# A change to a kernel

A Trainium2 kernel in raw Bass. Each change is traced through the code before it is run; then its result is given, and at the end why.

## The inputs

From the reference program:

~~~python
D_MODEL = 1024
BATCH = 1
SEQ = 256
DEPTH = 2
PL_DIM = 256
N_EVEN = (DEPTH + 1) // 2
N_ODD = DEPTH // 2
CONV_A_WIDTH = D_MODEL
CONV_A_KERNEL = 3
GDN_HEADS = 8
GDN_HEAD_DIM = 128
GDN_WIDTH = GDN_HEADS * GDN_HEAD_DIM
GDN_CONV_KERNEL = 4
GDN_CHUNK = 64
HGRN_HEAD_DIM = 128
HGRN_WIDTH = 2 * D_MODEL
HGRN_HEADS = HGRN_WIDTH // HGRN_HEAD_DIM
HGRN_CHUNK = 32
EVEN_IN = 4 * CONV_A_WIDTH + 4 * GDN_WIDTH + 2 * GDN_HEADS
EVEN_MIX = CONV_A_WIDTH + GDN_WIDTH
ODD_IN = 4 * HGRN_WIDTH
ODD_MIX = HGRN_WIDTH
DEEPNORM_ALPHA = (2.0 * DEPTH) ** 0.25
DEEPNORM_BETA = (8.0 * DEPTH) ** -0.25
NORM_EPS = 1e-5
DEPTH_2 = 1
HEAD_DIM = 64
N_HEADS = D_MODEL // HEAD_DIM
ML_HEADS = N_HEADS // 4
FOX_HEADS = (N_HEADS - ML_HEADS) // 2
MOBA_HEADS = N_HEADS - ML_HEADS - FOX_HEADS
FOX_W = FOX_HEADS * HEAD_DIM
ML_W = ML_HEADS * HEAD_DIM
MOBA_W = MOBA_HEADS * HEAD_DIM
Q_BLOCK = 128
ML_CHUNK = 64
ML_CONV = 4
MOBA_BLOCK = 256
MOBA_TOPK = 3
ALIBI_MAX = 8.0
EPS = 1e-6
def setup_inputs(seed=0):
    out = dict(first_inputs(seed))
    for name, value in second_inputs(seed + 1).items():
        if name != "x":
            out[name + "_2"] = value
    return out
def setup_inputs(seed=0):
    import zlib
    import numpy as np
    out = dict(_drawn_inputs(seed))
    spreads = {}
    factors = {'a_log': 2.791,
     'gdn_norm_g': 8.0,
     'lower_bounds': 8.0,
     'hgrn_norm_g': 8.0,
     'b_ada_2': 6.011,
     'norm1_g_2': 8.0,
     'norm2_g_2': 8.0,
     'fox_f_bias_2': 8.0,
     'fox_q_g_2': 8.0,
     'fox_k_g_2': 8.0,
     'ml_conv_b_2': 189.711,
     'ml_i_bias_2': 200.0,
     'ml_f_bias_2': 64.0,
     'ml_h_g_2': 58.32,
     'moba_q_g_2': 8.0,
     'moba_k_g_2': 8.0}
    for name, (base, spread) in spreads.items():
        noise = np.random.default_rng([zlib.crc32(name.encode()), seed]).standard_normal(out[name].shape)
        drawn = base * np.exp(spread * noise) if base else spread * noise
        out[name] = __import__('jax').numpy.asarray(drawn.astype(out[name].dtype))
    for name, factor in factors.items():
        out[name] = (out[name] * factor).astype(out[name].dtype)
    return out
~~~

## The kernel

This version passes the check below. Parts that the changes do not touch are left out, as marked.

~~~python
import math
from contextlib import ExitStack
import numpy as np
import concourse.bass as bass
from concourse import mybir
F32 = mybir.dt.float32
F32R = mybir.dt.float32r
U32 = mybir.dt.uint32
ALU = mybir.AluOpType
ACT = mybir.ActivationFunctionType
AX = mybir.AxisListType
P = 128
T = 256
NT = T // P
D = 1024
# ... lines 16 to 23 left out
HGRN_GROUPS = 4
# ... lines 25 to 30 left out
FOX, ML, MOBA = 6, 4, 6
HD = 64
# ... lines 33 to 48 left out
QT = {"fq": 0, "fk": 3, "mq": 6, "mk": 8, "mo": 10, "bq": 12, "bk": 15}
N_QT = 18
# ... lines 51 to 62 left out
    def __init__(self, kind, args, engines, banks, slabs, readers, opens, read_in=None, half=None):
        self.kind, self.args, self.engines, self.banks = kind, args, engines, banks
        self.slabs, self.readers, self.opens = slabs, readers, opens
        self.name = (kind,) + args
        self.read_in = read_in or self.name
# ... lines 68 to 70 left out
def plan(stage):
    script, slabs = [], []
    ring, open_banks, rows = [4, 5, 6, 7], {}, []
    def step(kind, *args, on, banks=(), slab=(), readers=None, opens=True, read_in=None, half=None):
        at = []
        for s in slab:
            if s not in slabs:
                slabs.append(s)
            at.append(slabs.index(s))
        if readers is None:
            readers = "".join(e for e in on if e in "SV")
        script.append(Step(kind, args, on, tuple(banks), at, readers, opens, read_in, half))
# ... lines 83 to 89 left out
        banks = (bank(),)
# ... lines 91 to 95 left out
    def unit_tokens(kind, *args, on, slab, parts, part, readers=None, halves=True, first="T"):
# ... lines 97 to 100 left out
        last = part == parts - 1
        banks, slab = open_banks[args], (slab + (part,),)
        if halves:
            step("first", kind, *args, part, on=first if last else "T", banks=banks, slab=slab, readers="",
                 opens=part == 0, half=0)
# ... lines 106 to 121 left out
    def pair(name, g, on, readers=None):
# ... lines 123 to 131 left out
    def ada(i):
# ... lines 133 to 161 left out
    def rms(i):
# ... lines 163 to 195 left out
        return pair(name, g, on="TVS", readers="V")
    def gdn(g):
# ... lines 198 to 212 left out
        out += [later(step, "gv", g, 0, on="TS", banks=(0,)),
                later(step, "gs", g, on="TS", banks=(1,)),
                later(step, "gks", g, on="TV", banks=(2,)),
                later(step, "gv", g, 1, on="TS", banks=(3,)),
                later(step, "go", g, on="T", banks=(0, 1), readers="S", read_in=("gq", g, pieces(g, 2)[-1][0]))]
        out += [later(step, "gq", g, p, on="S") for p, _ in pieces(g, 2)]
        out += [later(step, "gz", g, on="V")]
        out += [later(step, "gr", g, p, on="TSV", banks=[2 + i for i in pairs], readers="V") for p, pairs in pieces(g, 2)]
        return out
    def norm_k(g):
        return later(step, "norm", "k", g, on="TSV", banks=(0, 1), readers="V")
    for u in conv("k", 0) + conv("v", 0):
        u()
    step("ba", on="TV", banks=(0,))
    norm_k(0)()
    step("ba1", on="SV")
    conv("q", 0)[0]()
    step("ba2", on="SV")
    conv("q", 0)[1]()
    a = []
    for hf in range(2):
        for p in range(2):
            a += [later(unit, name, hf, p, on=on, slab=(name, hf, p))
                  for name, on in (("ah", "TS"), ("ac", "TV"), ("az", "TS"), ("ab", "TV"))]
    interleave(chain=gdn(0), fill=pair("zb", 0, "TS") + conv("k", 1) + conv("v", 1) + [norm_k(1)] + conv("q", 1) + a[:8])
    interleave(chain=gdn(1), fill=a[8:12] + pair("zb", 1, "TS") + a[12:])
    step("wg", on="V")
    step("c1", on="SV")
    step("xl", on="S")
# ... lines 242 to 244 left out
    def hgrn(g):
        out = []
        for i in range(NL):
            out.append((later(step, "hm", g, i, on="T", banks=(0, 1) if i % 2 else (2, 3), readers="V",
                              read_in=("hp", g, i)), 1.0))
            out.append((later(step, "hy", g, i + 1, on="V"), 0.0))
            if i:
                out.append((later(step, "hp", g, i - 1, on="V"), 0.0))
        more = g + 1 < HGRN_GROUPS
        out += [(later(step, "hp", g, NL - 1, on="V"), 0.0)]
        out += [(later(step, "hc", g, on="TS", banks=(2,)), 0.7),
                (later(step, "ho", g, on="T", banks=(0, 1), readers="S",
                       read_in=("hq", g, pieces(g, HGRN_GROUPS)[-1][0])), 1.0)]
        out += [(later(step, "hq", g, p, on="S"), 0.0) for p, _ in pieces(g, HGRN_GROUPS)]
        out += [(later(step, "hz", g, on="V"), 0.0)]
        if more:
            out += start(g + 1)
        out += [(later(step, "hr", g, p, on="TSV", banks=[2 + i for i in pairs], readers="V"), 1.0)
                for p, pairs in pieces(g, HGRN_GROUPS)]
        return out
    def start(g):
        return [(later(step, "hd", g, on="TV", banks=(0, 1)), 1.0),
                (later(step, "hy", g, 0, on="V"), 0.0)]
    def gates(g):
        return pair("f", g, "TSV", readers="S") if g < HGRN_GROUPS else []
    def queries(g):
        return pair("q1", g, "TS") if g < HGRN_GROUPS else []
    def values(g):
        return token_pair("i", g, on="TS", readers="S")
# ... lines 274 to 280 left out
    step("lb", on="VS")
    step("lb2", on="V")
    for u in gates(0) + queries(0):
        u()
    interleave([(lambda: None, 1.0)] + start(0), values(0))
    for g in range(HGRN_GROUPS):
        last = g == HGRN_GROUPS - 1
        interleave(chain=hgrn(g), fill=gates(g + 1) + pair("z1", g, "TS") + queries(g + 1)
                   + (ada(3) + early_out if last else values(g + 1)))
# ... lines 290 to 292 left out
    def feat(j):
        if j in (3, 4):
            unit("feat", j, on="TVS", slab=("feat", j), readers="V")
        else:
            unit("feat", j, on="TS", slab=("feat", j))
    def root(i, b):
        step("qn", i, b, on="TSV", banks=(b,), readers="V")
    step("mod", 0, on="V")
    rms(0)
    ada(9)[0]()
    quarters(4)
    ada(4)[0]()
    step("wg2", on="V")
    unit("gates", 0, on="TV")
    unit("gates", 1, on="TV")
    feat(8)
    step("ga", on="VS")
    feat(0)
    step("gb", on="VS")
    root(1, 2)
    feat(1)
    step("gd", on="V")
    root(0, 0)
    step("gsp", on="GV")
    feat(2)
    root(0, 1)
    step("gcol", on="TV", banks=(3,))
    feat(3)
    root(0, 2)
    feat(4)
    step("grow", 0, on="TV", banks=(0, 1, 2))
    feat(5)
    step("grow", 1, on="TV", banks=(0, 1))
    feat(6)
    step("gm", on="VS")
    feat(7)
    root(1, 0)
    values2 = sum([token_pair("val", n, on="TS", readers="S") for n in range(2)], [])
# ... lines 331 to 334 left out
    step("mb", on="V")
    ada(5)[0]()
    for n in range(HEADS + 2):
# ... lines 338 to 351 stand in the diff
    end_row()
    while ring[0] != 4:
        bank()
    for n in range(2):
        unit_tokens("out2", n, on="TV", slab=("out2", n), parts=2, part=0, halves=False)
    by_tokens(*[("out2", n, 1, 2) for n in range(2)], on="TV", readers="V")
    end_row()
    step("mod", 1, on="V")
    rms(1)
    ada(10)[0]()
    quarters(5)
    ada(11)[0]()
    end_row()
    for j in range(FF):
        unit("ff", j, on="TSV", slab=("ff", j), halves=False)
    for n in range(2):
        for k in range(6):
            unit_tokens("down", n, on="TV", slab=("down", n), parts=6, part=k, readers="V", halves=k == 5, first="TV")
# ... lines 370 to 384 left out
gr:1:1 pl:0:0 out:0:1:2 first:out:0:0:3 first:out:0:1:3 out:0:0:3 out:0:1:3 xt:0:0:0 pl:0:1 ada:0:0 ada:0:1 xt:0:0:1
xt:0:1:0 ada:1:0 ada:1:1 adat:0 xt:0:1:1 first:gate:0:0:0 first:gate:0:0:1 gate:0:0:0 gate:0:0:1 first:gate:0:1:0
adat:1 xt:1:1 first:gate:0:1:1 gate:0:1:0 xt:1:0 gate:0:1:1 ada:2:0 ada:2:1 first:f:0:0 xt:1:3 xt:1:2 adat:2
# ... lines 388 to 394 left out
ada:3:0 hm:3:2 first:z1:3:1 hm:3:3 z1:3:1 hm:3:4 ada:3:1 hm:3:5 adat:3 out:1:0:0 hm:3:6 out:1:1:0 hc:3 out:1:0:1 ho:3
out:1:1:1 hr:3:1 hr:3:0 out:1:0:2 pl:1:0 out:1:1:2 first:out:1:1:3 first:out:1:0:3 out:1:0:3 out:1:1:3 xt:2:0:0 pl:1:1
ada:8:0 ada:8:1 xt:2:0:1 xt:2:1:0 xt:2:1:1 ada:6:0 ada:6:1 adat:8 first:gate:1:0:0 first:gate:1:0:1 gate:1:0:0
# ... lines 398 to 408 stand in the diff
first:down:1:5 down:1:5
"""
ORDER_S = """
# ... lines 412 to 419 left out
split:39:39 gq:1:0 gq:1:1 gr:1:0 gr:1:1 pl:0:0 lna:0:0 xt:0:0:0 lna:0:1 pl:0:1 split:40:45 xt:0:0:1 ada:0:1 xt:0:1:0
split:41:46 ada:1:1 split:42:47 xt:0:1:1 first:gate:0:0:1 split:43:48 gate:0:0:1 first:gate:0:1:1 split:44:51 xt:1:0
xt:1:1 gate:0:1:1 split:45:52 ada:2:1 split:46:53 xt:1:3 xt:1:2 f:0:0 split:47:54 f:0:1 split:48:55 q1:0:0 split:49:56
# ... lines 423 to 427 left out
ada:3:1 split:79:88 split:80:89 hc:3 split:81:90 hq:3:1 hq:3:0 split:82:91 hr:3:0 split:83:92 hr:3:1 pl:1:0 lna:1:0
lna:1:1 xt:2:0:0 pl:1:1 split:84:98 xt:2:1:0 xt:2:0:1 ada:8:1 split:85:99 ada:6:1 xt:2:1:1 split:86:100
first:gate:1:0:1 rms:0:0:0 split:87:101 gate:1:0:1 first:gate:1:1:1 rms:0:1:0 rms:0:0:1 gate:1:1:1 rms:0:1:1 ada:7:1
xt:4:0 xt:4:2 ada:9:1 xt:4:3 xt:4:1 split:88:108 ada:4:1 split:89:109 ga gb split:90:110 feat:8 split:91:111 qn:1:2
feat:0 split:92:112 qn:0:0 feat:1 qn:0:1 split:93:113 feat:2 qn:0:2 split:95:115 split:94:114 feat:3 split:96:116
# ... lines 433 to 439 stand in the diff
split:120:146 ff:13 split:121:147 ff:14 split:122:148 ff:16 split:123:149 ff:15 split:124:150 ff:17 split:125:151
ff:18 split:126:152 ff:19 split:127:153 ff:20 ff:21 split:128:154 split:129:155 split:130:156 split:131:157
split:132:158 split:133:159 split:134:160 split:136:162 split:135:161 split:137:163 split:138:164
# ... lines 443 to 456 left out
lnb:0:1:0 split:40:45 lnb:0:1:1 split:41:46 xt:0:0:1 xt:0:1:0 split:42:47 adat:0 xt:0:1:1 first:gate:0:0:1 split:43:48
gate:0:0:1 adat:1 first:gate:0:1:1 split:44:51 xtl:1:0 xtl:1:1 gate:0:1:1 split:45:52 xtl:1:3 xtl:1:2 split:46:53
f:0:0 f:0:1 split:47:54 adat:2 split:48:55 split:49:56 split:50:57 hy:0:0 hd:0 hy:0:1 hy:0:2 hp:0:0 split:51:58 hp:0:1
# ... lines 460 to 465 left out
hp:3:2 hy:3:3 split:76:85 hy:3:4 hp:3:3 hy:3:5 hy:3:6 hp:3:5 hp:3:4 split:77:86 adat:3 split:78:87 hy:3:7 split:79:88
hp:3:6 hz:3 split:80:89 split:81:90 hr:3:0 split:82:91 split:83:92 mod:0 hr:3:1 first:out:1:1:3 first:out:1:0:3
lna:1:0 lnb:1:0:0 out:1:0:3 out:1:1:3 lna:1:1 lnb:1:0:1 lnb:1:1:0 lnb:1:1:1 split:84:98 xt:2:0:0 xt:2:0:1 split:85:99
adat:8 wg2 xt:2:1:0 xt:2:1:1 split:86:100 first:gate:1:0:1 split:87:101 gate:1:0:1 adat:6 first:gate:1:1:1 rmsb:0:0
gate:1:1:1 rmsb:0:1 xt:4:3 xt:4:1 adat:7 xtl:4:2 xtl:4:0 xtl:4:3 xtl:4:1 adat:9 split:88:108 gates:0 split:89:109
gates:1 ga gb split:90:110 gd split:91:111 qn:1:2 gcol gsp qn:0:0 split:92:112 qn:0:1 split:93:113 qn:0:2 split:95:115
# ... lines 472 to 478 stand in the diff
ff:7 split:116:142 split:115:141 split:117:143 ff:8 ff:9 split:118:144 split:119:145 ff:11 ff:10 split:120:146
split:121:147 ff:12 split:122:148 ff:13 ff:14 split:123:149 ff:15 ff:16 split:124:150 split:125:151 ff:17
split:126:152 ff:18 split:127:153 ff:19 ff:20 split:128:154 split:129:155 split:130:156 split:131:157 ff:21
# ... lines 482 to 489 left out
def in_order(script, slabs):
    halved = [i for i, name in enumerate(slabs) if name[0] not in WHOLE]
    splits = [Step("split", (k, i), "SV", (), [], "", True) for k, i in enumerate(halved)]
    splits.append(Step("split_top", (), "SV", (), [], "", True))
    steps = {s.name: s for s in script + splits}
    text = {"T": ORDER_T, "S": ORDER_S, "V": ORDER_V, "G": ORDER_G}
# ... lines 496 to 500 left out
STAGE = 2
def build(nc, wst, x_in, xt_in, pt_in, wba, wga, cst_in, msk_in, vec_in, lnrow, out):
# ... lines 503 to 512 left out
    with ctx:
        def sem(name):
            return ctx.enter_context(nc.semaphore(name))
        tensor_done, scalar_done, vector_done = sem("tensor_done"), sem("scalar_done"), sem("vector_done")
        gpsimd_done = sem("gpsimd_done")
        done = {"T": tensor_done, "S": scalar_done, "V": vector_done, "G": gpsimd_done}
# ... lines 519 to 527 left out
        def tensor_at(*name):
            return count("T", name)
        def scalar_at(*name):
            return count("S", name)
        def vector_at(*name):
            return count("V", name)
# ... lines 534 to 604 left out
        PS = ctx.enter_context(nc.psum_tensor("PS", [P, 8, SLAB], F32))
# ... lines 606 to 637 left out
        HK, HQ = A1.take(2 * HG, T), A1.take(2 * HG, T)
# ... lines 639 to 648 left out
        Q2 = A2.take(N_QT, T)
# ... lines 650 to 665 left out
        SC, PTT = sc[:, 0], sc[:, 1]
        AY = Arena("values", y_at + 8 * T * 4, 8 * T)
        V2 = AY.take(NT, D)
# ... lines 669 to 690 left out
        def bank_of(*name):
            return script[where[name]].banks[0]
# ... lines 693 to 696 left out
        def head(h):
            fam, i = ("f", h) if h < FOX else ("m", h - FOX) if h < FOX + ML else ("b", h - FOX - ML)
            return QT[fam + "q"] + i // 2, QT[fam + "k"] + i // 2, (h % 2) * HD, h * HD, h // 2
# ... lines 700 to 708 left out
        block = ctx.enter_context(nc.Block())
        @block.sync
        def _(sp):
# ... lines 712 to 714 left out
                    sp.wait_ge(tensor_done, counts["T"][script[last_use[before]].name])
# ... lines 716 to 740 left out
        def _(pe):
            def mm(o, lhsT, rhs, start=True, stop=True):
                return pe.matmul(o, lhsT, rhs, start=start, stop=stop)
            def claim(step):
                n = where[step.name]
                for b in step.banks if step.opens else ():
                    before = [s for s in script[:n] if b in s.banks]
                    if before:
                        for r in before[-1].readers or "":
                            pe.wait_ge(done[r], count(r, before[-1].read_in))
# ... lines 751 to 840 left out
            def odd(ap, i):
                return ap.rearrange("p (b s) -> p b s", s=2 * LEVELS[i])[:, :, LEVELS[i]:2 * LEVELS[i]]
# ... lines 843 to 856 left out
            def t_gu(step, g, i, c):
# ... lines 858 to 865 left out
                for h in range(HG):
                    m = c * HG + h
                    for b in range(2):
                        r = slice(b * HD, (b + 1) * HD)
                        last = mm(odd(PS[r, 2 + c, h * P:(h + 1) * P], i), XI[:, m, r], odd(PM[:, m, :], i))
# ... lines 871 to 968 left out
            def t_adat(step, i):
                pe.wait_ge(scalar_done, scalar_at("ada", i, 1))
# ... lines 971 to 976 left out
            def t_hd(step, g):
# ... lines 978 to 980 left out
                for c in range(NT):
                    for h in range(HG):
                        s = slice(c * P, (c + 1) * P)
                        last = mm(PS[:, c, h * P:(h + 1) * P], HK[:, g % 2 * HG + h, s], HQ[:, g % 2 * HG + h, s])
                last.then_inc(tensor_done, 1)
            def t_hm(step, g, i):
                pe.wait_ge(vector_done, vector_at("hy", g, i))
# ... lines 988 to 994 stand in the diff
                for h in range(HG):
                    m = g % 2 * HG + h
                    last = mm(PS[:, 2, h * P:(h + 1) * P], HK[:, m, 0:P], HQ[:, m, P:T])
                last.then_inc(tensor_done, 1)
            def t_ho(step, g):
# ... lines 1000 to 1003 left out
                for h in range(HG):
                    s = slice(h * P, (h + 1) * P)
# ... lines 1006 to 1031 left out
            def t_qn(step, i, b):
                pe.wait_ge(scalar_done, scalar_at("feat", 6 * i + b))
# ... lines 1034 to 1039 left out
            def t_grow(step, part):
# ... lines 1041 to 1043 left out
                for b, pr in enumerate(pairs):
                    for a in range(2):
                        j = 2 * pr + a
                        o = a * T
                        mm(PS[:, b, o:o + P], ONES[:], GSP[0][:, j, :])
                        tot = NLS[:, 0, gate_of(j):gate_of(j) + 1].to_broadcast([P, P])
# ... lines 1050 to 1079 stand in the diff
            def t_out2(step, n, part):
                pe.wait_ge(vector_done, vector_at("mln"))
                pe.wait_ge(vector_done, vector_at("pv", FOX - 1 if part == 0 else HEADS - 1))
                tokens(step, part, y_tile, KC).then_inc(tensor_done, 1)
# ... lines 1084 to 1089 left out
                parts[kind](step, *args)
            parts = {"first": t_first, "ba": t_ba, "k": unit2, "q": unit2, "v": unit2, "zb": unit2, "ah": unit2, "ac": unit2,
                     "az": unit2, "ab": unit2, "gc": t_gc, "norm": t_norm, "vtr": t_vtr, "gk": t_gk, "gkk": t_gkk,
                     "gp": t_gp, "gu": t_gu, "gx": t_gx, "gv": t_gv, "gs": t_gs, "gks": t_gks, "go": t_go, "gr": t_gr,
# ... lines 1094 to 1100 stand in the diff
                mm(PS[:, 7, :], ONES[:], ONES[:].unsqueeze(1).to_broadcast([P, 4, P]))
            for step in order["T"]:
                claim(step)
                parts[step.kind](step, *step.args)
        @block.scalar
        def _(act):
# ... lines 1107 to 1126 left out
                    act.wait_ge(tensor_done, counts["T"][script[last_use[halved[k - SPLIT_RING]]].name])
# ... lines 1128 to 1175 left out
            def s_norm(kind, g):
                act.wait_ge(tensor_done, tensor_at("norm", kind, g))
                b = bank_of("norm", kind, g)
                rsqrt_and_square(flat(SQ), R2[:], PS[:, b:b + 2, :].rearrange("p b n -> p (b n)"), 1.0, 1).then_inc(scalar_done, 1)
            def s_gv(g, c):
                act.wait_ge(tensor_done, tensor_at("gv", g, c))
                fn(tiles(VN, c * HG, HG), PS[:, bank_of("gv", g, c), :], ACT.Copy).then_inc(scalar_done, 1)
# ... lines 1183 to 1203 left out
            def s_zb(g, p):
# ... lines 1205 to 1207 left out
                fn(tiles(ZB, 2 * p, 2), PS[:, bank_of("zb", g, p), :], ACT.Silu).then_inc(scalar_done, 1)
            def s_ah(hf, p):
# ... lines 1210 to 1212 left out
                fn(AH, PS[:, bank_of("ah", hf, p), :], ACT.Copy).then_inc(scalar_done, 1)
            def s_az(hf, p):
# ... lines 1215 to 1217 left out
                fn(AZ, PS[:, bank_of("az", hf, p), :], ACT.Silu).then_inc(scalar_done, 1)
# ... lines 1219 to 1255 left out
            def gate_half(name, layer, n, c):
# ... lines 1257 to 1260 left out
                b = bank_of("gate", layer, n, 1)
# ... lines 1262 to 1269 left out
            def s_ada(i, part):
                act.wait_ge(tensor_done, tensor_at("ada", i, 1))
                n = ada_rows.index(i)
                if n:
                    act.wait_ge(tensor_done, tensor_at("adat", ada_rows[n - 1]))
                fn(MROW[:], PS[:, bank_of("ada", i, 1), :], ACT.Copy).then_inc(scalar_done, 1)
# ... lines 1276 to 1278 left out
            def s_f(g, p):
# ... lines 1280 to 1286 left out
                b = bank_of("f", g, p)
                fn(tiles(FS, g % 2 * HG + 2 * p, 2), PS[:, b, :], ACT.Sigmoid)
                fn(tiles(HK, g % 2 * HG + 2 * p, 2), PS[:, b, :], ACT.Sigmoid, scale=-1.0).then_inc(scalar_done, 1)
            def s_q1(g, p):
# ... lines 1291 to 1293 left out
                fn(tiles(HQ, g % 2 * HG + 2 * p, 2), PS[:, bank_of("q1", g, p), :], ACT.Silu).then_inc(scalar_done, 1)
            def s_z1(g, p):
# ... lines 1296 to 1298 left out
                fn(tiles(HZ, 2 * p, 2), PS[:, bank_of("z1", g, p), :], ACT.Silu).then_inc(scalar_done, 1)
            def s_i(g, part):
                act.wait_ge(tensor_done, tensor_at("i", g, 1))
                b = bank_of("i", g, 1)
# ... lines 1303 to 1314 left out
            def s_rms(i, c, n):
                last = ("gate", 1, n, 1) if i == 0 else ("out2", n, 1)
                act.wait_ge(vector_done, vector_at(*(last if c else ("first",) + last)))
                s = slice(n * SLAB, (n + 1) * SLAB)
# ... lines 1319 to 1324 left out
            def s_feat(j):
                b = bank_of("feat", j)
                if j in (3, 4):
                    act.wait_ge(vector_done, vector_at("feat", j))
                    for a in range(2):
                        t = 2 * j + a
                        last = fn(Q2[:, t, :], CV2[:, j % 2, a * T:(a + 1) * T], ACT.Silu, bias=v("mlb", t - QT["mq"]))
                    last.then_inc(scalar_done, 1)
                    return
                act.wait_ge(tensor_done, tensor_at("feat", j))
                if j == 5:
                    fn(tiles(Q2, 2 * j, 2), PS[:, b, :], ACT.Sigmoid).then_inc(scalar_done, 1)
                    return
                if j in (6, 7):
                    act.wait_ge(vector_done, vector_at("qn", 0, j - 6))
                slot = SQ_SLOTS[j // 6][j % 3]
                fn(tiles(Q2, 2 * j, 2), PS[:, b, :], ACT.Copy)
                fn(SQ2[:, slot, :], PS[:, b, :], ACT.Square).then_inc(scalar_done, 1)
            def s_qn(i, b):
                act.wait_ge(tensor_done, tensor_at("qn", i, b))
                at = roots.index((i, b))
                if at:
                    act.wait_ge(vector_done, vector_at("qn", *roots[at - 1]))
                y = SQ2[:, SQ_SLOTS[i][b], :]
                link(rsqrt(y, PS[:, b, :], 1.0 / HD, 1))
                for a in range(2):
                    s = slice(a * T, (a + 1) * T)
                    last = fn(R2Q[:, s], y[:, s], ACT.Square, scale=math.sqrt(0.5 / HD * q_gain(2 * b + a)))
# ... lines 1353 to 1359 left out
            def s_val(n, part):
                act.wait_ge(tensor_done, tensor_at("val", n, 1))
                b = bank_of("val", n, 1)
                fn(V2[:, :, n * SLAB:(n + 1) * SLAB], PS[:, b:b + 2, :], ACT.Copy).then_inc(scalar_done, 1)
            def s_gm():
                act.wait_ge(vector_done, vector_at("gm"))
                for h in range(FOX, FOX + ML):
                    for c in range(NT):
                        fn(B2[:, h, rows(c)], B2[:, h, rows(c)], ACT.Exp, bias=MX[:, h, c:c + 1])
                fn(EM, MX[:, FOX:FOX + ML, :], ACT.Exp).then_inc(scalar_done, 1)
            def s_score(h):
                act.wait_ge(vector_done, vector_at("score", h))
                for c in range(NT):
                    last = fn(SC[:, h % 2, rows(c)], SC[:, h % 2, rows(c)], ACT.Exp, scale=-1.0, bias=MX[:, h, c:c + 1],
                              accum_out=SM[:, h, c:c + 1])
                last.then_inc(scalar_done, 1)
# ... lines 1376 to 1385 stand in the diff
                    fn(SQ2[:, 0, a * T:(a + 1) * T], PS[:, 3, 0:T], ACT.Square)
                    fn(YML[:, a, :], PS[:, 3, 0:T], ACT.Copy).then_inc(scalar_done, 1)
                    return
                fn(YH[:, t, :], PS[:, 3, 0:T], ACT.Copy).then_inc(scalar_done, 1)
            def s_mln():
                act.wait_ge(tensor_done, tensor_at("mln"))
                rsqrt_and_square(SQ2[:, 1, :], SQ2[:, 0, :], PS[:, 0, :], 1.0 / HD, 1).then_inc(scalar_done, 1)
            def s_ff(j):
# ... lines 1394 to 1396 left out
                fn(SG[:, j % 2, :], PS[:, bank_of("ff", j), 0:T], ACT.Silu).then_inc(scalar_done, 1)
            parts = {"setup": s_setup, "c1": s_c1, "split": s_split, "split_top": s_split_top, "xs": s_xs, "ba1": s_ba1, "ba2": s_ba2, "k": s_conv("k"),
                     "q": s_conv("q"), "v": s_conv("v"), "gc": s_gc, "norm": s_norm, "gv": s_gv, "gs": s_gs, "gx": s_gx,
                     "gq": s_gq, "gr": s_gr, "zb": s_zb, "ah": s_ah, "az": s_az, "pl": s_pl, "xl": s_xl, "lna": s_lna,
                     "xt": s_xt, "first": s_first, "gate": s_gate, "ada": s_ada, "lb": s_lb, "f": s_f, "q1": s_q1,
                     "z1": s_z1, "i": s_i, "hc": s_hc, "hq": s_hq,
                     "hr": s_hr, "rms": s_rms, "feat": s_feat, "qn": s_qn, "ga": s_ga, "gb": s_gb, "val": s_val,
                     "gm": s_gm, "score": s_score, "turn": s_turn, "pv": s_pv, "mln": s_mln, "ff": s_ff}
            mine, table = 0, None
            for step in order["S"]:
# ... lines 1407 to 1415 left out
        @block.vector
        def _(dve):
# ... lines 1418 to 1451 left out
            def v_split(k, i):
                dve.wait_ge(scalar_done, scalar_at("split", k, i))
                n = _width(slabs[i])
                if k == 0:
                    s = slice(HALF // 2, HALF)
# ... lines 1457 to 1498 left out
            def v_conv(kind, first):
                def part(g, p):
# ... lines 1501 to 1507 left out
                    conv(two(CV[:, i % 2, :]), two(PS[:, bank_of(kind, g, p), :]),
# ... lines 1509 to 1616 left out
            def v_xt(i, *at):
# ... lines 1618 to 1627 left out
                if q == 1:
                    dve.wait_ge(vector_done, vector_at("mod", i - 4))
# ... lines 1630 to 1645 left out
            def v_adat(i):
                dve.wait_ge(tensor_done, tensor_at("adat", i))
# ... lines 1648 to 1685 left out
            def v_hy(g, i):
                r = slice(g % 2 * HG, (g % 2 + 1) * HG)
                q, k, f = HQ[:, r, :], HK[:, r, :], FS[:, r, :]
# ... lines 1689 to 1709 left out
            def v_hz(g):
                for p, _ in pieces(g, HGRN_GROUPS):
# ... lines 1712 to 1719 left out
            def v_rmsb(i, c):
                dve.wait_ge(scalar_done, scalar_at("rms", i, c, 1))
# ... lines 1722 to 1737 left out
            def v_gates(part):
                dve.wait_ge(tensor_done, tensor_at("gates", part))
                b = bank_of("gates", part)
# ... lines 1741 to 1754 left out
            def spread(eng, lnk, c, tmp):
                eng.tensor_tensor(GSP[c][:, 0:FOX, :], rep(triu, FOX), bc(NLS[:, c, 0:FOX], P), ALU.mult)
                eng.tensor_tensor(GSP[c][:, FOX:FOX + ML, :], rep(triu, ML), bc(NLS[:, c, FOX + ML:NG], P), ALU.mult)
                lnk(eng.tensor_tensor(tmp, rep(ident, ML), bc(GA[:, c, FOX:FOX + ML], P), ALU.mult))
                o = GSP[c][:, FOX:FOX + ML, :]
# ... lines 1760 to 1766 left out
            def v_grow(part):
                dve.wait_ge(tensor_done, tensor_at("grow", part))
                for j in range(FOX) if part == 0 else range(FOX, FOX + ML):
                    b, o = (j - (0 if part == 0 else FOX)) // 2, (j % 2) * T
# ... lines 1771 to 1774 left out
            def v_gm():
                for h in range(FOX, FOX + ML):
# ... lines 1777 to 1779 left out
                for h in range(FOX, FOX + ML):
                    last = tt(MX[:, h, :], MX[:, h, :], GCC[:, :, gate_of(h)], ALU.max)
                link(last)
                ts(MX[:, FOX:FOX + ML, :], MX[:, FOX:FOX + ML, :], -1.0, None, ALU.mult).then_inc(vector_done, 1)
            def v_feat(j):
                dve.wait_ge(tensor_done, tensor_at("feat", j))
                conv(two(CV2[:, j % 2, :]), two(PS[:, bank_of("feat", j), :]),
                            lambda a, k: v("mlw", (2 * j - QT["mq"] + a) * 4 + k), 4).then_inc(vector_done, 1)
            def v_qn(i, b):
                dve.wait_ge(scalar_done, scalar_at("qn", i, b))
                y, x = SQ2[:, SQ_SLOTS[i][b], :], PS[:, b, :]
                last = stt(x, x, L2_EPS * HD, R2Q, ALU.add, ALU.mult)
                spans = [(0, 2)] if b != 1 else [(0, 1), (1, 1)]
                for a, n in spans:
                    m = 2 * b + a
                    q2 = tiles(Q2, m + (0 if i == 0 else QT["bq"]), n)
# ... lines 1796 to 1798 left out
                for a, n in spans:
                    m = 2 * b + a
                    q2 = tiles(Q2, m + (0 if i == 0 else QT["bq"]), n)
                    last = stt(q2, x[:, a * T:(a + n) * T], -1.5 * q_gain(m), q2, ALU.add, ALU.mult)
                last.then_inc(vector_done, 1)
            def v_mb():
                for i in range(MOBA):
                    slope = 2.0 ** (-8.0 * (i + 1) / MOBA)
# ... lines 1807 to 1818 stand in the diff
                        last = stt(s[:, rows(c)], b[:, rows(c)], SCALE64, B2[:, h, rows(c)], ALU.mult, ALU.mult,
                                   accum_out=SM[:, h, c:c + 1])
                    last.then_inc(vector_done, 1)
# ... lines 1822 to 1826 left out
            def v_ratio(h):
                if FOX <= h < FOX + ML:
                    link(stt(RI[:, h, :], SM[:, h, :], -1.0, SM[:, h, :], ALU.mult, ALU.max))
                    link(tt(RI[:, h, :], RI[:, h, :], EM[:, h - FOX, :], ALU.max))
                    link(dve.reciprocal(RI[:, h, :], RI[:, h, :]))
                else:
                    dve.wait_ge(scalar_done, scalar_at("score", h))
# ... lines 1834 to 1838 left out
            def v_mlz():
                dve.wait_ge(scalar_done, scalar_at("pv", FOX + ML - 1))
                for a in range(2):
                    last = stt(YML[:, a, :], YML[:, a, :], v("mlg", a), Q2[:, QT["mo"] + a, :], ALU.mult, ALU.mult)
                last.then_inc(vector_done, 1)
            def v_mln():
                dve.wait_ge(scalar_done, scalar_at("mln"))
                link(newton(PS[:, 0, :], SQ2[:, 1, :], SQ2[:, 0, :], flat(YML), 1.0 / HD, L2_EPS))
                split_y(flat(YML), FOX // 2, 2).then_inc(vector_done, 1)
            def v_pv(h):
                dve.wait_ge(scalar_done, scalar_at("pv", h))
                tt(YL[:, h // 2, :], PS[:, 3, 0:T], as_float(YH[:, h // 2, :]), ALU.subtract).then_inc(vector_done, 1)
            def residual(name, gain, tmp):
                def part(step, n, c):
                    dve.wait_ge(tensor_done, tensor_at(*step))
                    s = slice(n * SLAB, (n + 1) * SLAB)
                    link(tt(tmp[:, c, s], PS[:, bank_of(name, n, 0) + c, :], LNW[:, gain, s], ALU.mult))
                    return tt(X[:, c, s], X[:, c, s], tmp[:, c, s], ALU.add)
                return part
            add_out2, add_down = residual("out2", 0, XN), residual("down", 1, XR)
            firsts = {"out": add_out, "gate": add_gate, "out2": add_out2, "down": add_down}
            def v_out2(n, part):
                add_out2(("out2", n, part), n, 1).then_inc(vector_done, 1)
            def v_down(n, part):
                add_down(("down", n, part), n, 1).then_inc(vector_done, 1)
            def v_ff(j):
                dve.wait_ge(scalar_done, scalar_at("ff", j))
                link(tt(HT[:, j % 2, :], SG[:, j % 2, :], PS[:, bank_of("ff", j), T:2 * T], ALU.mult))
# ... lines 1867 to 1869 left out
            parts = {"setup": v_setup, "split": v_split, "split_top": v_split_top, "xs": v_xs, "wg": v_wg, "pv": v_pv, "ba": v_ba, "ba1": v_ba1, "ba2": v_ba2, "c1": v_c1, "k": v_conv("k", 8), "q": v_conv("q", 0),
# ... lines 1871 to 1873 left out
                     "adat": v_adat, "mod": v_mod, "lb": v_lb, "lb2": v_lb2, "f": v_f, "hd": v_hd,
                     "hy": v_hy, "hp": v_hp, "hr": v_hr, "gz": v_gz, "hz": v_hz, "rmsb": v_rmsb, "gates": v_gates, "wg2": v_wg2,
                     "ga": v_ga, "gb": v_gb, "gd": v_gd, "gsp": v_gsp, "gcol": v_gcol, "grow": v_grow, "gm": v_gm,
                     "feat": v_feat, "qn": v_qn, "mb": v_mb, "mlz": v_mlz, "xtl": v_xtl, "score": v_score, "ratio": v_ratio, "mln": v_mln,
                     "out2": v_out2, "down": v_down, "ff": v_ff}
            dve.wait_ge(gpsimd_done, gpsimd_at("setup"))
            mine = 0
            for step in order["V"]:
# ... lines 1882 to 1885 left out
        @block.gpsimd
        def _(pool):
# ... lines 1888 to 1903 left out
            def g_gsp():
                pool.wait_ge(vector_done, vector_at("gd"))
                tmp = GTMP[0]
                tt(GSP[0][:, 0:FOX, :], rep(triu, FOX), bc(NLS[:, 0, 0:FOX], P), ALU.mult)
                tt(GSP[0][:, FOX:FOX + ML, :], rep(triu, ML), bc(NLS[:, 0, FOX + ML:NG], P), ALU.mult)
                link(tt(tmp, rep(ident, ML), bc(GA[:, 0, FOX:FOX + ML], P), ALU.mult))
                o = GSP[0][:, FOX:FOX + ML, :]
# ... lines 1911 to 1920 left out
def _slab(name, w):
    kind, a = name[0], name[1:]
    narrow = {"q": ("even", 4096), "k": ("even", 5120), "v": ("even", 6144), "zb": ("even", 7168),
              "ah": ("even", 0), "ac": ("even", 1024), "ab": ("even", 2048), "az": ("even", 3072),
              "q1": ("odd", 0), "f": ("odd", 2048), "z1": ("odd", 6144)}
# ... lines 1926 to 1929 left out
    elif kind in ("feat", "ff"):
# ... lines 1931 to 1933 left out
    else:
        m, n, part = {"i": (w["odd"][:, 4096:6144], a[0], a[-1]), "out": (w["out"][a[0] % 2], a[1 % len(a)], a[-1]),
# ... lines 1936 to 1951 left out
def kernel(**inputs):
# ... lines 1953 to 1955 left out
    _, slabs = plan(STAGE)
# ... lines 1957 to 1959 left out
    fq, fk, fv, ff, mq, mk, mv, mi, mf, mo, bq, bk, bv = (w2[:, a:b] for a, b in zip(at[:-1], at[1:]))
    feat = np.concatenate([fq, fk, mq, mk, mo, bq, bk], axis=1)
# ... lines 1962 to 1998 left out
~~~

## The check

Each version is built for the chip and then run in the instruction-level simulator with its race detector on. The run must end, and the outputs must be finite and agree with the reference within bounds. A version can fail by a data race, a semaphore race, a deadlock, NaN or inf, wrong values, a read of memory that it has not written, or a refusal by the build. The simulator fills memory that was never written with NaN and refuses most reads of bytes that still belong to an earlier tile.

## Change 1, to the kernel above

~~~diff
--- before.py
+++ after.py
@@ -338,14 +338,16 @@
         if 1 <= n <= HEADS:
             step("ratio", n - 1, on="V")
         if n < HEADS:
-            step("score", n, on="TV" if FOX <= n < FOX + ML else "TVS", banks=(n % 2,), readers="V")
+            if n % 2 == 0:
+                step("scores", n // 2, on="T", banks=(0, 1), readers="V", read_in=("score", n + 1))
+            step("score", n, on="V" if FOX <= n < FOX + ML else "VS")
         if 1 <= n <= HEADS:
             step("turn", n - 1, on="TS", banks=(2,))
         if n >= 2:
-            if n % 2 == 0:
-                step("pv", n - 2, on="T", banks=(3,))
-            else:
-                step("pv", n - 2, on="TS" if FOX < n - 2 < FOX + ML else "TSV", banks=(3,), opens=False)
+            if n % 2:
+                ml = FOX < n - 2 < FOX + ML
+                step("pvs", n // 2 - 1, on="T", banks=(3,), readers="S" if ml else "SV", read_in=("pv", n - 2))
+                step("pv", n - 2, on="S" if ml else "SV")
         if n == 12:
             step("mlz", on="V")
             step("mln", on="TSV", banks=(0,), readers="V")
@@ -398,11 +400,10 @@
 gate:1:0:1 first:gate:1:1:0 adat:6 first:gate:1:1:1 gate:1:1:0 gate:1:1:1 ada:7:0 ada:7:1 ada:9:0 ada:9:1 xt:4:0
 xt:4:3 xt:4:1 xt:4:2 ada:4:0 adat:7 adat:9 ada:4:1 gates:0 first:feat:8 gates:1 feat:8 first:feat:0 qn:1:2 feat:0
 first:feat:1 gcol qn:0:0 feat:1 first:feat:2 qn:0:1 feat:2 first:feat:3 qn:0:2 feat:3 first:feat:4 grow:0 first:feat:6
-feat:4 first:feat:5 feat:5 grow:1 feat:6 first:feat:7 qn:1:0 feat:7 first:val:0:0 qn:1:1 score:0 val:0:0 first:val:0:1
-score:1 score:2 turn:0 val:0:1 first:val:1:0 turn:1 score:4 score:3 pv:0 pv:1 turn:2 val:1:0 first:val:1:1 turn:3
-score:5 score:6 turn:4 pv:2 pv:3 score:7 score:8 turn:5 val:1:1 turn:6 pv:4 pv:5 ada:5:0 turn:7 score:9 score:10
-turn:8 pv:6 pv:7 score:11 score:12 turn:9 pv:8 pv:9 turn:10 score:13 mln turn:11 ada:5:1 adat:4 score:15 adat:5
-turn:12 pv:10 pv:11 score:14 turn:13 pv:12 pv:13 out2:0:0 turn:14 out2:1:0 turn:15 pv:14 pv:15 first:out2:0:1
+feat:4 first:feat:5 feat:5 grow:1 feat:6 first:feat:7 qn:1:0 feat:7 first:val:0:0 qn:1:1 scores:0 val:0:0 first:val:0:1 scores:1 turn:0 val:0:1 turn:1 first:val:1:0 scores:2 turn:2 pvs:0 turn:3
+val:1:0 scores:3 turn:4 pvs:1 first:val:1:1 turn:5 scores:4 turn:6 pvs:2 val:1:1 turn:7 scores:5 turn:8 pvs:3
+ada:5:0 turn:9 scores:6 turn:10 pvs:4 turn:11 mln ada:5:1 adat:4 scores:7 adat:5 turn:12 pvs:5 turn:13 out2:0:0
+turn:14 pvs:6 out2:1:0 turn:15 pvs:7 first:out2:0:1
 first:out2:1:1 out2:0:1 out2:1:1 ada:10:0 ada:10:1 xt:5:0 xt:5:3 xt:5:2 ada:11:0 xt:5:1 adat:10 ada:11:1 adat:11 ff:0
 ff:1 ff:2 ff:3 ff:5 ff:4 ff:6 ff:7 ff:8 ff:9 ff:11 ff:10 ff:12 ff:13 ff:14 ff:15 ff:16 ff:17 ff:18 ff:19 ff:20 ff:21
 down:0:0 down:0:1 down:0:2 down:0:3 down:0:4 first:down:0:5 down:1:0 down:0:5 down:1:1 down:1:2 down:1:3 down:1:4
@@ -433,7 +434,7 @@
 feat:5 split:97:117 feat:4 feat:6 split:98:118 qn:1:0 feat:7 split:99:119 qn:1:1 score:0 split:100:120 score:1 score:2
 val:0:1 turn:0 split:101:123 turn:1 score:3 turn:2 gm score:4 pv:1 turn:3 score:5 pv:3 turn:4 turn:5 split:102:124
 val:1:1 turn:6 pv:5 turn:7 score:10 turn:8 pv:7 turn:9 score:11 pv:9 turn:10 score:12 mln ada:5:1 turn:11 score:13
-turn:12 pv:11 turn:13 score:15 score:14 split:103:125 split:104:126 pv:13 turn:14 turn:15 pv:15 rms:1:0:0 rms:1:0:1
+turn:12 pv:11 turn:13 score:14 score:15 split:103:125 split:104:126 pv:13 turn:14 turn:15 pv:15 rms:1:0:0 rms:1:0:1
 rms:1:1:0 rms:1:1:1 split:105:131 split:106:132 ada:10:1 xt:5:2 xt:5:0 ada:11:1 xt:5:3 xt:5:1 split:107:133
 split:108:134 ff:1 ff:0 split:109:135 ff:2 split:110:136 ff:3 split:111:137 split:113:139 ff:4 split:112:138 ff:5 ff:6
 split:114:140 ff:7 split:116:142 ff:9 split:115:141 split:117:143 ff:8 ff:10 split:118:144 ff:11 split:119:145 ff:12
@@ -472,7 +473,7 @@
 split:94:114 feat:3 grow:0 split:96:116 feat:4 mod:1 grow:1 split:97:117 mb split:98:118 qn:1:0 gm score:0 qn:1:1
 ratio:0 split:99:119 score:1 score:2 ratio:1 split:100:120 ratio:2 score:3 score:4 ratio:3 split:101:123 ratio:4 pv:1
 score:5 score:6 ratio:5 ratio:6 score:7 pv:3 score:8 ratio:7 ratio:8 pv:5 score:9 score:10 ratio:9 ratio:10 score:11
-score:12 ratio:11 mlz ratio:12 score:13 mln ratio:13 pv:11 adat:4 split:102:124 score:15 score:14 adat:5 ratio:14
+score:12 ratio:11 mlz ratio:12 score:13 mln ratio:13 pv:11 adat:4 split:102:124 score:14 score:15 adat:5 ratio:14
 split:103:125 ratio:15 pv:13 split:104:126 pv:15 first:out2:0:1 first:out2:1:1 rmsb:1:0 out2:0:1 out2:1:1 rmsb:1:1
 split:105:131 split:106:132 xt:5:1 xt:5:3 xtl:5:0 adat:10 xtl:5:1 xtl:5:2 adat:11 xtl:5:3 split:107:133 split:108:134
 ff:1 ff:0 split:109:135 split:110:136 ff:2 split:111:137 ff:4 ff:3 split:112:138 split:113:139 ff:5 ff:6 split:114:140
@@ -988,7 +989,10 @@
                 for c in range(NT):
                     for h in range(HG):
                         m, s = g % 2 * HG + h, slice(c * P, (c + 1) * P)
-                        last = mm(PS[:, step.banks[c], h * P:(h + 1) * P], HK[:, m, s], HQ[:, m, s])
+                        for b in range(2):
+                            r = slice(b * HD, (b + 1) * HD)
+                            last = mm(odd(PS[r, step.banks[c], h * P:(h + 1) * P], i),
+                                      HK[:, m, c * P + b * HD:c * P + (b + 1) * HD], odd(HQ[:, m, s], i))
                 last.then_inc(tensor_done, 1)
             def t_hc(step, g):
                 pe.wait_ge(vector_done, vector_at("hy", g, NL))
@@ -1050,30 +1054,33 @@
                         mm(PS[:, b, o + P:o + T], ONES[:], tot, stop=False)
                         last = mm(PS[:, b, o + P:o + T], ONES[:], GSP[1][:, j, :], start=False)
                 last.then_inc(tensor_done, 1)
-            def t_score(step, h):
-                q, k, r, _, _ = head(h)
+            def t_scores(step, p):
+                q, k = head(2 * p)[:2]
                 for t in (q, k):
-                    if FOX <= h < FOX + ML:
+                    if FOX <= 2 * p < FOX + ML:
                         pe.wait_ge(scalar_done, scalar_at("feat", t // 2))
                     else:
-                        pe.wait_ge(vector_done, vector_at("qn", int(h >= FOX), (t - (QT["bq"] if h >= FOX else 0)) // 2))
-                o = PS[:, step.banks[0], :]
-                mm(o[:, 0:P], Q2[r:r + HD, q, 0:P], Q2[r:r + HD, k, 0:P])
-                mm(o[:, P:3 * P], Q2[r:r + HD, q, P:T], Q2[r:r + HD, k, :]).then_inc(tensor_done, 1)
+                        i = int(2 * p >= FOX)
+                        pe.wait_ge(vector_done, vector_at("qn", i, (t - (QT["bq"] if i else 0)) // 2))
+                for queries, o, keys in ((slice(0, P), slice(0, P), slice(0, P)), (slice(P, T), slice(P, 3 * P), slice(0, T))):
+                    for a in range(2):
+                        r = slice(a * HD, (a + 1) * HD)
+                        last = mm(PS[:, a, o], Q2[r, q, queries], Q2[r, k, keys])
+                last.then_inc(tensor_done, 1)
             def t_turn(step, h):
                 pe.wait_ge(vector_done, vector_at("ratio", h))
                 for j in range(3):
                     last = pe.transpose(PS[:, 2, j * P:(j + 1) * P], SC[:, h % 2, j * P:(j + 1) * P], ident)
                 last.then_inc(tensor_done, 1)
-            def t_pv(step, h):
-                pe.wait_ge(scalar_done, scalar_at("turn", h))
-                pe.wait_ge(scalar_done, scalar_at("val", h // 8, 1))
-                _, _, r, vcol, _ = head(h)
-                o = PS[r:r + HD, 3, :]
-                pt = PTT[:, h % 2, :]
-                mm(o[:, 0:P], V2[:, 0, vcol:vcol + HD], pt[:, 0:P])
-                mm(o[:, P:T], V2[:, 0, vcol:vcol + HD], pt[:, P:2 * P], stop=False)
-                mm(o[:, P:T], V2[:, 1, vcol:vcol + HD], pt[:, 2 * P:3 * P], start=False).then_inc(tensor_done, 1)
+            def t_pvs(step, p):
+                pe.wait_ge(scalar_done, scalar_at("turn", 2 * p + 1))
+                pe.wait_ge(scalar_done, scalar_at("val", 2 * p // 8, 1))
+                for o, c, block in ((slice(0, P), 0, 0), (slice(P, T), 0, 1), (slice(P, T), 1, 2)):
+                    for h in (2 * p, 2 * p + 1):
+                        _, _, r, vcol, _ = head(h)
+                        last = mm(PS[r:r + HD, 3, o], V2[:, c, vcol:vcol + HD], PTT[:, h % 2, block * P:(block + 1) * P],
+                                  start=block < 2, stop=block != 1)
+                last.then_inc(tensor_done, 1)
             def t_mln(step):
                 pe.wait_ge(scalar_done, scalar_at("pv", FOX + ML - 1))
                 mm(PS[:, 0, :], bd64, SQ2[:, 0, :]).then_inc(tensor_done, 1)
@@ -1094,7 +1101,7 @@
                      "out": t_out, "pl": t_pl, "xt": t_xt, "gate": t_gate, "f": unit1, "q1": unit1, "z1": unit1,
                      "i": t_i, "ada": t_ada, "adat": t_adat, "hd": t_hd, "hm": t_hm, "hc": t_hc, "ho": t_ho,
                      "hr": t_hr, "gates": t_gates, "feat": t_feat, "val": t_val, "qn": t_qn, "gcol": t_gcol,
-                     "grow": t_grow, "score": t_score, "turn": t_turn, "pv": t_pv, "mln": t_mln, "out2": t_out2,
+                     "grow": t_grow, "scores": t_scores, "turn": t_turn, "pvs": t_pvs, "mln": t_mln, "out2": t_out2,
                      "ff": t_ff, "down": t_down}
             pe.wait_ge(gpsimd_done, gpsimd_at("setup"))
             for _ in range(6):
@@ -1376,10 +1383,10 @@
             def s_turn(h):
                 act.wait_ge(tensor_done, tensor_at("turn", h))
                 if h >= 2:
-                    act.wait_ge(tensor_done, tensor_at("pv", h - 2))
+                    act.wait_ge(tensor_done, tensor_at("pvs", h // 2 - 1))
                 fn(PTT[:, h % 2, :], PS[:, 2, 0:3 * P], ACT.Copy).then_inc(scalar_done, 1)
             def s_pv(h):
-                act.wait_ge(tensor_done, tensor_at("pv", h))
+                act.wait_ge(tensor_done, tensor_at("pvs", h // 2))
                 t = h // 2
                 if FOX // 2 <= t < (FOX + ML) // 2:
                     a = t - FOX // 2
@@ -1807,12 +1814,12 @@
                     last = stt(B2[:, FOX + ML + i, :], dist3, slope, mask3, ALU.mult, ALU.add)
                 last.then_inc(vector_done, 1)
             def v_score(h):
-                dve.wait_ge(tensor_done, tensor_at("score", h))
+                dve.wait_ge(tensor_done, tensor_at("scores", h // 2))
                 if FOX <= h < FOX + ML:
                     dve.wait_ge(scalar_done, scalar_at("gm"))
                 if h >= 2:
                     dve.wait_ge(tensor_done, tensor_at("turn", h - 2))
-                b = PS[:, bank_of("score", h), 0:3 * P]
+                b = PS[:, h % 2, 0:3 * P]
                 s = SC[:, h % 2, :]
                 if FOX <= h < FOX + ML:
                     for c in range(NT):
~~~

### Trace

1. The hunks, in order.
- plan: `score` loses T and its banks. A new T step `scores` (pair p) takes banks (0, 1) with `read_in=("score", n + 1)`. `pv` loses T, and a new T step `pvs` takes bank 3 with `read_in=("pv", n - 2)`.
- ORDER_T: the score/turn/pv stretch is rewritten with `scores:p` and `pvs:p`.
- ORDER_S and ORDER_V: only `score:15 score:14` becomes `score:14 score:15`.
- t_hm: each [128,128] product becomes two 64-partition products on odd columns.
- t_scores and t_pvs replace t_score and t_pv; the parts table follows.
- s_turn, s_pv and v_score wait on the new names; v_score takes bank `h % 2` directly.

2. t_hm. Output is `odd(PS[r, step.banks[c], ...], i)`, r = 0:64 or 64:128; lhsT is 64 columns of HK, and the moving operand is `odd(HQ[:, m, s], i)`. For i with LEVELS[i] = L the 128 columns give 128/(2L) blocks of L, so 64 columns on both sides, and shapes agree. Output starts at partitions 0 and 64, both legal column tiles, the same form as t_gu's `odd(PS[r, 2 + c, ...], i)`. Each product is one complete start/stop, so a later product's clearing of bits in the bank loses no open sum. Even columns now keep older bank contents. Whether v_hp masks or skips them lies in left-out lines, so this stays open without a verdict.

3. New names. `head(2 * p)[:2]` gives q and k tiles; both heads of a pair share them since i // 2 is equal for 2p and 2p+1 (FOX = 6 and ML = 4 are even). a = 0, 1 selects rows 0:64 and 64:128, matching `(h % 2) * HD`. Banks a = h % 2 match v_score's `PS[:, h % 2, 0:3 * P]`. The two row tiles write different banks, which suits the rule in the Trainium skill's PSUM page that different row tiles must not write one bank at once. Operands hold.

4. t_pvs. Heads 2p and 2p+1 write partitions 0:64 and 64:128 of bank 3. Columns P:T open with block 1 (start, no stop) and close with block 2. Each head's next start in its own quadrants comes only after its group, and the other head sits in other quadrants, so bits are not cleared mid-group. It waits `scalar_at("turn", 2 * p + 1)`; on S `turn` runs 0, 1, 2 ... in order, so turn 2p has finished too. V2 readiness: `val` index 2p // 8 is 0 for p = 0..3 and 1 for p = 4..7, with columns h * 64 up to 511 then 512 on. Closed.

5. PTT reuse: s_turn(h) waits on `tensor_at("pvs", h // 2 - 1)`. For h = 2 and 3 that is pvs:0, in T order `turn:2 pvs:0 turn:3`. S turn:2 waits for T pvs:0, which waits for S turn:1: no cycle. T turn:3 claims bank 2 and waits for S turn:2, which needs pvs:0, already ahead in T. That holds.

6. Bank 3 reads: pvs:1 waits for the readers of pvs:0 at ("pv", 1): S and V. V order has `ratio:4 pv:1 score:5`; S has `score:4 pv:1 turn:3`. T needs pvs:1 only after turn:4 and scores:3. For heads 7 and 9 only S reads, and `ml = FOX < n - 2 < FOX + ML` selects 7 and 9. Counts match.

7. mln: bank 0's preceding user in the script is scores:6, whose read_in is score:13, so T mln now waits V score:13. V reaches it after `mlz ratio:12`. ratio:12 needs S score:12, ahead of S mln; score:13 needs T turn:11, ahead of mln in T. No cycle there.

8. First trip: scores:0. Its claim runs `for b in step.banks if step.opens else ()`, with b = 0 and b = 1, and waits for `before[-1].readers` at `count(r, before[-1].read_in)`. Bank 0: root(1, 0), `step("qn", i, b, on="TSV", banks=(b,), readers="V")`, gives a wait on V qn:1:0. Which step is last on bank 1?

9. `root` is the printed generator of qn steps, and qn:1:1 stands in all three orders. Printed calls before the gap are root(1,2), root(0,0), root(0,1), root(0,2) and root(1,0). From `def root` to the loop the only left-out lines are 331 to 334, just after `values2`; the loop body, fully shown in the diff, makes no root. So root(1, 1) is in those four lines, after grow:1 (banks 0, 1) and before scores:0. Bank 1's last earlier user is therefore qn:1:1, and T must wait `vector_done >= count("V", qn:1:1)` before issuing scores:0.

10. V order, in an unchanged line: `qn:1:0 gm score:0 qn:1:1`, followed by `ratio:0`. V meets score:0 before qn:1:1. v_score(0) begins `dve.wait_ge(tensor_done, tensor_at("scores", 0))`. T order is `qn:1:1 scores:0`. So:
- T stands at scores:0, needing the increment of V qn:1:1.
- V stands at score:0, needing the increment of T scores:0, and cannot step past it to qn:1:1.

11. Could another engine supply the missing counts? The vector_done target counts V's steps through qn:1:1, the one after score:0, and V cannot complete that one while blocked. tensor_done at scores:0 comes from the `last.then_inc(tensor_done, 1)` that ends t_scores, after the claim. S has `qn:1:1 score:0`; its qn work finishes, and then score:0 waits for V. Nothing breaks the loop.

12. Before the change score:0 claimed bank 0 only, whose last reader qn:1:0 precedes it on V; bank 1 was claimed by score:1, which V reaches after qn:1:1. Pairing the heads moved bank 1's claim ahead of that read, while the V order was edited only at 14 and 15.

13. Remaining places. scores:7 waits on V mln (bank 0) and V score:13 (bank 1), both ahead of score:14 on V. In T, adat:4 lies before scores:7 and V has adat:4 before score:14. The 14/15 swap agrees with read_in = score:15 for scores:7. No further cycle appears in the printed lines.

14. Weighing: the t_hm columns depend on unseen lines and, at most, alter values. The cycle T scores:0 → V qn:1:1 → V score:0 → T scores:0 holds on every schedule, because both engines follow fixed lists. The forecast is that the run stops, with TensorE and VectorE waiting on each other at the first score pair.

Verdict before the run: it deadlocks (chance of passing: 4 in 100).

### Result

The version deadlocked.

~~~text
DeadlockException: Deadlock detected!
simulate(): machine quiescent with 13 timeline(s) still parked — deadlock:
  Core 0: DVE waits for PE, PE waits for DVE.
  Core 0: DVE is stuck at I-12479 (CustomDveAnt, kernel.py:1831): tensor_done (Sem100) is 387 and must be >= 388. PE I-7005 (Matmult, kernel.py:744) would add 1, but comes 4 instructions after I-7001, where PE is stuck; 95 more instructions would add to it.
  Core 0: PE is stuck at I-7001 (EventSemaphore, just before kernel.py:744): vector_done (Sem102) is 365 and must be >= 367. DVE I-13120 (ISA, kernel.py:1831) would add 1, but comes 3 instructions after I-12479, where DVE is stuck; 122 more instructions would add to it.
  Core 0: PL is stuck at I-13115 (EventSemaphore, just after kernel.py:1918): barrier_Pool_Activation_PE_DVE_SP_gather (Sem96) is 0
~~~

## Trying a fix

Step 10 found this. PE I-7001 is the claim of scores:0: vector_done is 365 and must be 367, score:0 being 366 and qn:1:1 367. DVE I-12479 is score:0, needing tensor_done 388 from PE I-7005. ORDER_V must put qn:1:1 before score:0.

~~~diff
--- before.py
+++ after.py
@@ -471,5 +471,5 @@
 gate:1:1:1 rmsb:0:1 xt:4:3 xt:4:1 adat:7 xtl:4:2 xtl:4:0 xtl:4:3 xtl:4:1 adat:9 split:88:108 gates:0 split:89:109
 gates:1 ga gb split:90:110 gd split:91:111 qn:1:2 gcol gsp qn:0:0 split:92:112 qn:0:1 split:93:113 qn:0:2 split:95:115
-split:94:114 feat:3 grow:0 split:96:116 feat:4 mod:1 grow:1 split:97:117 mb split:98:118 qn:1:0 gm score:0 qn:1:1
+split:94:114 feat:3 grow:0 split:96:116 feat:4 mod:1 grow:1 split:97:117 mb split:98:118 qn:1:0 gm qn:1:1 score:0
 ratio:0 split:99:119 score:1 score:2 ratio:1 split:100:120 ratio:2 score:3 score:4 ratio:3 split:101:123 ratio:4 pv:1
 score:5 score:6 ratio:5 ratio:6 score:7 pv:3 score:8 ratio:7 ratio:8 pv:5 score:9 score:10 ratio:9 ratio:10 score:11
~~~

T and S already run qn:1:1 before the first score, so V can finish it before T claims bank 1. The printed orders, walked through pvs:7, show no other cycle. No step or space is added, only later vector counts for score:0. What remains is a value fault or race that the stop hid: the odd columns of t_hm rest on a left-out v_hp, and the pair steps have never run. Chance of passing: 85 in 100.

The patched version passed the check.

The pass confirms that the order list was the fault and that no second one lay behind it in the simulator; the patched version was not run on a chip. It cures the fault and gives up only score:0 ahead of qn:1:1 on V, which the pair's claim rules out anyway. The forecast's "only later vector counts for score:0" is false: qn:1:1's count falls from 367 to 366. No other printed place needs mending.

## Why change 1 failed

The rule comes from the code: `claim` makes T wait, for each bank of a step, for the last readers of that bank's previous user, and each engine follows its ORDER list in sequence.

The same V order stood in the passing kernel. There `banks=(n % 2,)` made score:0 claim bank 0 only.

A chip would hang too (not run): these are real semaphore waits, and the Trainium skill's page on debugging hangs lists unsatisfiable waits as a cause.

The trace in hindsight. The forecast of the trace was right. Steps 8 to 10 decided it, and they hold.

Step 9 placed root(1, 1) in left-out lines by elimination. The message supports it: the awaited count is two above the one reached, which fits score:0 and then qn:1:1 in V's order.

Step 2 left open whether the even columns of t_hm's output are masked. The patched version keeps that hunk unchanged and passes the check, so in the simulator the doubt closes. The orders that steps 4 to 7 and 13 checked for mln, pvs and scores:7 likewise stand in the patched version.

To carry over. When a step in a kernel with hand-ordered engine queues is merged so that it claims more banks at once, take the last reader of each newly claimed bank and check that it comes, in that reader's own queue, before any step that waits on the merged one, directly or through another engine's queue.
